# A change to a kernel

A Trainium2 kernel in raw Bass. Each change is traced through the code before it is run; then its result is given, and at the end why.

## The inputs

From the reference program:

~~~python
D_MODEL = 1024
BATCH = 1
SEQ = 1024
DEPTH = 1
GRID_W = 64
CTX_LEN = 256
HEAD_DIM = 64
A_HEADS = 8
A_KV_HEADS = 2
A_WINDOW = 128
A_BLOCK = 128
B_HEADS = 8
NA_MAX_KH = 8
NA_KW = 16
NA_ROW_BLOCK = 2
A_WIDTH = A_HEADS * HEAD_DIM
A_KV_WIDTH = A_KV_HEADS * HEAD_DIM
B_WIDTH = B_HEADS * HEAD_DIM
MIX_WIDTH = A_WIDTH + B_WIDTH
IN_COLS = A_WIDTH + 2 * A_KV_WIDTH + 3 * B_WIDTH
FFN_HIDDEN = -(-8 * D_MODEL // (3 * 256)) * 256
N_MOD = 6
ROPE_BASE = 10000.0
EPS = 1e-6
CHUNK = 64
D_MIX = D_MODEL
D_A = D_MIX // 2
D_B = D_MIX - D_A
A_HEADS_2 = 4
A_HEAD_DIM = D_A // A_HEADS_2
B_HEADS_2 = 4
B_DK = D_B // 2
B_DV = D_B
B_HEAD_K = B_DK // B_HEADS_2
B_HEAD_V = B_DV // B_HEADS_2
B_GATE_RANK = 16
B_GATE_TAU = 16.0
D_FF = 4 * D_MODEL
D_IN = 2 * D_A + 2 * B_DK + 2 * B_DV + B_GATE_RANK
_drawn_inputs = setup_inputs
def setup_inputs(seed=0):
    out = dict(first_inputs(seed))
    for name, value in second_inputs(seed + 1).items():
        if name != "x":
            out[name + "_2"] = value
    return out
def setup_inputs(seed=0):
    import zlib
    import numpy as np
    out = dict(_drawn_inputs(seed))
    spreads = {}
    factors = {'norm1_g': 4.218,
     'qn_a': 8.0,
     'kn_a': 8.0,
     'sink_a': 8.0,
     'qn_b': 8.0,
     'kn_b': 8.0,
     'rpb_b': 8.0,
     'on_a': 3.521,
     'on_b': 3.519,
     'norm2_g': 2.826,
     'gmlp_ln_g_2': 19.262,
     'gmlp_ln_b_2': 45.446,
     'gla_out_g_2': 10.122,
     'gmlp_bs_2': 8.0,
     'gmlp_out_g_2': 6.361,
     'post_mix_g_2': 2.957,
     'pre_ff_g_2': 2.773,
     'post_ff_g_2': 3.1}
    for name, (base, spread) in spreads.items():
        noise = np.random.default_rng([zlib.crc32(name.encode()), seed]).standard_normal(out[name].shape)
        drawn = base * np.exp(spread * noise) if base else spread * noise
        out[name] = __import__('jax').numpy.asarray(drawn.astype(out[name].dtype))
    for name, factor in factors.items():
        out[name] = (out[name] * factor).astype(out[name].dtype)
    return out
~~~

## The kernel

This version passes the check below. Parts that the changes do not touch are left out, as marked.

~~~python
from contextlib import ExitStack
import numpy as np
import concourse.bass as bass
from concourse import mybir
F32 = mybir.dt.float32
F32R = mybir.dt.float32r
ALU = mybir.AluOpType
ACT = mybir.ActivationFunctionType
AX_X = mybir.AxisListType.X
ds = bass.ds
P = 128
D = 1024
S = 1024
CTX = 256
# ... lines 15 to 17 left out
HD = 64
A_KV = 128
AW = 512
KVW = A_KV + AW
GRID = 64
PN = 256
# ... lines 24 to 28 left out
PAIRS = 4
RB = 31
NE = 14
NI = 9
# ... lines 33 to 35 left out
def bcast(ap, axis, n):
    shape = list(ap.shape)
    return ap.unsqueeze(axis).broadcast_to(shape[:axis] + [n] + shape[axis:])
def program(nc, t, out):
    BASE, TOP = 16512, 229344
    place = [BASE]
    def at(name, shape, dt, offset):
        return nc.alloc_sbuf_tensor_at(name, [P] + shape, dt, offset=offset)
    def region(size):
        offset = place[0]
# ... lines 46 to 53 left out
    ident = fixed("ident", [P])
# ... lines 55 to 58 left out
    neg_sink = fixed("neg_sink", [8])
    row_mask = fixed("row_mask", [NI])
    col_mask = fixed("col_mask", [GRID])
# ... lines 62 to 74 left out
    ring = region(40 * 1024)
    ht = region(64 * 1024)
# ... lines 77 to 85 left out
    xn = at("xn", [2, D], F32, xnr)
# ... lines 87 to 92 left out
    q_nat = at("q_nat", [NT, D], F32, nat)
    k_off = nat + NT * D * 4
    v_off = k_off + 10 * KVW * 4
    k_nat = at("k_nat", [10, KVW], F32, k_off)
    v_nat = at("v_nat", [10, KVW], F32, v_off)
    mod_1 = at("mod_1", [4, D], F32, k_off)
# ... lines 99 to 105 stand in the diff
    prob_t = [at("prob_t0", [2, 7 * P], F32, ring + 13440), at("prob_t1", [2, 7 * P], F32, xnr)]
    edge = at("edge", [2, NE, GRID], F32, ring + 20608)
# ... lines 108 to 121 stand in the diff
    norm2 = at("norm2", [D], F32, rope_at)
    rpb_pad = nc.dram_tensor("rpb_pad", [RPAD + 8 * RPH + RPAD], F32, kind="Internal").ap()
    RPL = RPAD + 8 * RPH + RPAD
    rpb_skew = nc.dram_tensor("rpb_skew", [GRID * (RPL + 1)], F32, kind="Internal").ap()
    mod_dram = nc.dram_tensor("mod_dram", [4, D], F32, kind="Internal").ap()
    ctx = ExitStack()
    with ctx:
        ps = ctx.enter_context(nc.psum_tensor("ps", [P, 8, 512], F32))
# ... lines 130 to 132 left out
        def early(name):
            early_sems.append(nc.alloc_semaphore(name=name))
            return early_sems[-1]
# ... lines 136 to 143 left out
        cond_done = early("cond_done")
        part_done, part_evac, mod_done, mod_added = early("part_done"), early("part_evac"), early("mod_done"), early("mod_added")
        w_landed, w_landed_2, w_hi_done, w_lo_done = sem("w_landed"), sem("w_landed_2"), sem("w_hi_done"), sem("w_lo_done")
# ... lines 147 to 149 left out
        dense_done, dense_evac = sem("dense_done"), sem("dense_evac")
        hsum_done, hms_done, hrs_done = early("hsum_done"), early("hms_done"), early("hrs_done")
        modb_in, neg_done = early("modb_in"), early("neg_done")
        hn_done, hg_done, roped = early("hn_done"), early("hg_done"), early("roped")
# ... lines 154 to 165 stand in the diff
        T_C, T_X, T_O, T_Z, T_M = 0, 2, 10, 18, 26
        def panel_of(w, col):
            return w[0].rearrange("(k p) n -> p k n", p=P)[:, :, col:col + PN] if isinstance(col, int) else \
                w[0].rearrange("(k p) n -> p k n", p=P)[:, :, ds(col, PN)]
# ... lines 170 to 174 left out
        def load_weights(sp, p, source, dst=None):
            if isinstance(p, int) and p in SECOND:
                if p > 1:
                    sp.wait_ge(w_lo_done, p - 1)
                sp.dma_start(stage_2[:, :].rearrange("p (k n) -> p k n", k=KT), source).then_inc(w_landed_2, 16)
                return
            if isinstance(p, int) and p - 1 in SECOND:
                sp.wait_ge(w_lo_done, p - 1)
            elif not isinstance(p, int) or p > 0:
                sp.wait_ge(w_lo_done, p)
            sp.dma_start(stage_up() if dst is None else dst, source).then_inc(w_landed, 16)
# ... lines 186 to 213 left out
        def norm_tile(pool, j, before, width, groups=1):
            cols = slice(groups * j, groups * j + groups)
# ... lines 216 to 240 left out
        def turn_tile(pe, j, b, before, bank0=4, step=2):
# ... lines 242 to 250 left out
        def turned_hi(act, j, b, before, bank0=4, at=0, step=2):
# ... lines 252 to 254 left out
        def turned_lo(dve, j, b, before, bank0=4, at=0, step=2):
            dve.wait_ge(th_done, before + j + 1)
            dve.tensor_tensor(tile_cols(ht_lo, j + at), turned(b, bank0, step), tile_cols(ht_hi, j + at).bitcast(F32), ALU.subtract).then_inc(tl_done, 1)
        def norms_pool(pool, n, before, width, groups=1, shift=None, shifts=0):
# ... lines 259 to 269 left out
        def turn_act(act, n, before, used, at=0):
# ... lines 271 to 275 left out
        def turn_dve(dve, n, before, source, gain, shifted=False, at=0):
# ... lines 277 to 286 left out
        def panel_used(p):
            if p < P_X:
                return dense_done, NC * (p + 1)
            if p < P_O:
                return dense_done, D_X + NT * (p - P_X + 1)
            return dense_done, D_O + NT * (p - P_O + 1)
# ... lines 293 to 302 left out
        def rows_pe(pe, p, slot, tiles, tiles_before, d0, lag=4, at=0, bank_of=None, weights=None):
# ... lines 304 to 306 left out
            for j in range(tiles):
# ... lines 308 to 310 left out
                bank = (bank_of or bank_of_row)(j)
# ... lines 312 to 322 left out
        X_PANELS = [("q", 0, PN, 0, True), ("q", PN, PN, 0, True), ("k", 0, A_KV, 1, True),
# ... lines 324 to 326 left out
        C_PANELS = [("k", 0, A_KV, 1, False), ("k", A_KV, PN, 3, False), ("k", A_KV + PN, PN, 3, False),
                    ("v", A_KV, PN, None, False), ("v", A_KV + PN, PN, None, False)]
        D_X = NC * len(C_PANELS)
        D_O = D_X + NT * len(X_PANELS)
# ... lines 331 to 338 left out
        def heads_act(act, panel, p_next, tiles, t0, d0, sq0):
            kind, col, width, gain, _ = panel
            if p_next is not None:
                split_hi(act, p_next, p_next % 2)
            for j, b in each_tile(act, tiles):
                act.wait_ge(dense_done, d0 + 1)
                act.wait_ge(dense_done, d0 + j + 1)
                bank = ps[:, b, 0:PN]
                if kind == "v":
                    act.activation(row_tile(v_nat, t0 + j, col, PN), bank, ACT.Copy).then_inc(dense_evac, 1)
# ... lines 349 to 355 stand in the diff
        def row_tile(nat, j, col, width):
            if isinstance(j, int):
                return nat[:, j, col:col + width]
# ... lines 359 to 364 stand in the diff
            dve.wait_ge(hrs_done, n + 1)
            dve.tensor_tensor(rows, rows, bcast(hrs[:, 0:tiles, 0:panel[2] // HD], 3, HD), ALU.mult).then_inc(hn_done, 1)
        def heads_dve(dve, panel, before, p_next, tiles, t0, d0, sq0, n, mods=None):
            if p_next is not None:
                split_lo(dve, p_next, p_next % 2)
            if before is not None:
                heads_scale(dve, before, tiles, t0, n - 1)
            kind, col, width, gain, _ = panel
            for j in range(tiles):
                if kind != "v":
# ... lines 375 to 397 left out
        def pool_gains(pool, panel, tiles, t0, n):
            kind, col, width, gain, turn = panel
            H = width // HD
            rows = head_rows(panel, tiles, t0)
# ... lines 402 to 407 left out
            for g in range(0, tiles, 4):
# ... lines 409 to 413 left out
                part = rows[:, g:g + 4]
# ... lines 415 to 425 left out
        ROPED = 6 * 2 * 3
# ... lines 427 to 445 left out
        def modx_dve_row(dve, m):
            dve.wait_ge(modx_b, m + 1)
            dve.wait_ge(modb_in, 16 * (m + 1))
# ... lines 449 to 500 stand in the diff
        def pool_c(pool):
            for j in range(2):
                norm_tile(pool, j, T_X, D)
            for j in range(2):
                shift_tile(pool, j, NC, shift_x)
            for s, turns in enumerate(TURNS):
# ... lines 507 to 538 left out
        def dve_c(dve):
# ... lines 540 to 547 left out
            last, n = None, 0
            for s, turns in enumerate(TURNS):
                if s < 4:
                    turn(turns[0])
                heads_dve(dve, C_PANELS[s], last, s + 1, NC, NT, NC * s, NC * s, n)
                last, n = (C_PANELS[s], n + 1) if C_PANELS[s][0] != "v" else (None, n)
                for j in turns[1 if s < 4 else 0:]:
                    turn(j)
        A, B = 0, 1
# ... lines 557 to 562 stand in the diff
                return first, P * (last - first + 1), first - (n - 1)
            if n < 2:
                return 0, 8 * GRID, 7 - 2 * n - 1
            if n >= 6:
                return 4, 8 * GRID, 8 - 2 * n + 7 - 1
            return n - 2, NI * GRID, None
# ... lines 569 to 706 stand in the diff
                act.activation(probs_s[:, j, first:8 + CTX + width], masked_s[:, j, first:8 + CTX + width], ACT.Exp, bias=low,
                               scale=-1.0, accum_out=den[:, n % 2, j, 0:1]).then_inc(exp_done, 1)
                return
            act.activation(probs[:, j, 0:CTX], ps[:, 2 * j, 0:CTX], ACT.Exp, bias=low, scale=-1.0,
# ... lines 711 to 765 stand in the diff
                    dve.memset(small[:, j, 5:6], 0.0)
                dve.wait_ge(band_in, 16) if ph == A else dve.wait_ge(bias_in, 32)
                if ph == A:
                    scores, start = both[:, CTX:2 * CTX + width], small[:, j, 3:4]
                    at0 = 5 * P if n == 0 else 0
                    table = band[:, :, :].rearrange("p a n -> p (a n)")[:, at0:at0 + CTX + width]
                else:
# ... lines 773 to 792 stand in the diff
            if not isinstance(u, int) or u > 0:
                dve.wait_ge(dn_step, u)
            total = den[:, n % 2, :, 0]
            if not joined(ph, n):
                dve.tensor_reduce(dsum[:, :], den[:, n % 2, :, 0:2], AX_X, ALU.add)
                dve.drain()
                total = dsum[:, :]
            if not isinstance(u, int) or u > 1:
                dve.wait_ge(on_evac, u - 1)
            dve.reciprocal(rden[:, n % 2, :], total).then_inc(dn_step, 1)
        def dve_o(dve, ph, i, n):
            u = unit(ph, i, n)
            dve.wait_ge(pv_done, u + 1)
            if not isinstance(u, int) or u > 0:
                dve.wait_ge(on_done, u)
            dve.tensor_copy(o_t[:, :], ps[:, 7, 0:P]).then_inc(ot_evac, 1)
        def dve_on(dve, ph, i, n):
# ... lines 810 to 884 stand in the diff
            sp.dma_start(rpb_pad[RPAD:RPAD + 8 * RPH].unsqueeze(0), flat).then_inc(pad_done, 16)
            sp.dma_start(rpb_pad[0:RPAD].unsqueeze(0), zero_row[0:1, :]).then_inc(pad_done, 16)
            sp.dma_start(rpb_pad[RPAD + 8 * RPH:].unsqueeze(0), zero_row[0:1, :]).then_inc(pad_done, 16)
            sp.wait_ge(pad_done, 48)
            sp.dma_start(rpb_skew.rearrange("(c n) -> c n", c=GRID)[:, 0:RPL],
                         bass.AP(rpb_pad.tensor, 0, [[0, GRID], [1, RPL]])).then_inc(skewed, 16)
            sp.wait_ge(dense_done, D_O)
# ... lines 892 to 898 stand in the diff
            sp.wait_ge(modx_stored, 256)
        @block.sync
        def _(sp):
            sp.dma_start(cond[:, 0, :], t["c"][0].rearrange("(p k) -> p k", k=KT)).then_inc(cond_in, 16)
            sp.dma_start(cond[:, 1, :], t["c_ctx"].rearrange("(p k) -> p k", k=KT)).then_inc(cond_in, 16)
            sp.dma_start(ident[:, :], t["k_ident"]).then_inc(pe_consts_in, 16)
# ... lines 905 to 917 left out
            for j in range(NT):
                sp.dma_start(q_nat[:, j, :], t["x"][0, j * P:(j + 1) * P, :]).then_inc(x_in[j], 16)
# ... lines 920 to 934 left out
        def _(pool):
# ... lines 936 to 941 left out
        def _(pe):
# ... lines 943 to 976 left out
        def _(act):
# ... lines 978 to 984 left out
            act_c(act)
            for n, panel in enumerate(X_PANELS[:8]):
                heads_act(act, panel, P_X + n + 1, NT, 0, D_X + NT * n, 6 + NT * n)
# ... lines 988 to 995 stand in the diff
        def _(dve):
            dve.memset(ps[:, 0:2, 0:PN], 0.0).then_inc(banks_clear, 1)
            for j in range(8):
# ... lines 999 to 1005 left out
                for d in range(2):
                    dst = mod_1[:, 2 * d + j // 4, (j % 4) * PN:(j % 4 + 1) * PN]
                    dve.tensor_tensor(dst, ps[:, 2 + d, 0:PN], dst, ALU.add).then_inc(mod_added, 1)
            dve.wait_ge(mod_added, 16)
            dve.scalar_tensor_tensor(out=gain_c, in0=gain_c, scalar=1.0, in1=norm1[:, :], op0=ALU.add, op1=ALU.mult).then_inc(mod_added, 1)
            for j in range(NC):
# ... lines 1012 to 1015 left out
                dve.tensor_tensor(xn[:, j, :], xn[:, j, :], shift_c, ALU.add).then_inc(xn_done, 1)
# ... lines 1017 to 1027 left out
            last = None
            for q, panel in enumerate(X_PANELS):
# ... lines 1030 to 1033 left out
                last, n = (panel, n + 1) if panel[0] != "v" else (None, n)
# ... lines 1035 to 1048 left out
        LOOK = 5
# ... lines 1050 to 1052 left out
        def seven(tag, n, kinds, w_up, w_down, rows_at, t_at, act_at, s_at, side_at, tiny_at, first=None):
# ... lines 1054 to 1093 left out
            rows = at(f"{tag}_rows", [NT, D], F32, rows_at)
# ... lines 1095 to 1112 left out
            def late_block(part, g, j):
                cols = slice(j * P, (j + 1) * P)
# ... lines 1115 to 1351 left out
            U = [at(f"{tag}_u{c}", [512], F32, ht + 2048 * od[c]) for c in range(n)]
            V = [at(f"{tag}_v{c}", [512], F32, ht + 2048 * ev[c]) for c in range(n)]
# ... lines 1354 to 1622 left out
        def merge_act(act):
            for j in range(NT):
# ... lines 1625 to 1627 left out
                for g in range(2):
                    last = act.activation(junk[:, g * AW:(g + 1) * AW], q_nat[:, j, g * AW:(g + 1) * AW], ACT.Square,
                                          accum_out=sumsq[:, 2 * j + g:2 * j + g + 1])
                last.then_inc(ss_done, 1)
# ... lines 1632 to 1636 left out
            for j in range(NT):
                act.wait_ge(merged, 3 * NT + j + 1)
                f1.square_row(act, j, q_nat[:, j, :])
                if 3 <= j < 7:
                    act.wait_ge(dense_done, D_O + 3 * NT + j - 3 + 1)
                    f1.row_hi(act, j - 3)
            act.wait_ge(dense_done, D_O + 4 * NT)
            act.wait_ge(x1_stored, 16 * NT)
            blocks_act(act, f1)
        def merge_dve(dve):
            dve.wait_ge(on_in, 32)
            def scale_groups(j, b):
                dve.wait_ge(rs_done, T_O + j + 1)
# ... lines 1650 to 1657 stand in the diff
            with dve.Fori(1, NT // 2) as i:
                for b in range(2):
                    turned_lo(dve, 2 * i + b - 2, b, T_O)
                    scale_groups(2 * i + b, b)
            split_lo(dve, P_O, 0)
# ... lines 1663 to 1666 left out
            dve.scalar_tensor_tensor(out=mod_2[:, 2, :], in0=mod_2[:, 2, :], scalar=1.0, in1=norm2[:, :],
                                     op0=ALU.add, op1=ALU.mult).then_inc(gain2_done, 1)
            def merge(p, j):
                n, cols = NT * p + j, slice(p * PN, (p + 1) * PN)
                dve.wait_ge(dense_done, D_O + n + 1)
                if n >= 2:
                    dve.wait_ge(merged, n - 1)
                dve.tensor_tensor(tmp[:, n % 2, :], ps[:, j % 4, 0:PN], mod_2[:, 0, cols], ALU.mult).then_inc(dense_evac, 1)
                dve.wait_ge(dense_evac, D_O + n + 1)
                if p == 0:
                    dve.wait_ge(x_in[j], 32)
                dve.tensor_tensor(q_nat[:, j, cols], q_nat[:, j, cols], tmp[:, n % 2, :], ALU.add).then_inc(merged, 1)
# ... lines 1679 to 1715 left out
        def load_x1(sp, m):
            j, h, _ = x2_part(m)
# ... lines 1718 to 1770 left out
        def swiglu_dve(dve):
            def finish(m):
                j, h, part = x2_part(m)
# ... lines 1774 to 1820 left out
        VW = D // 2
        KW = D // 4
        RANK = 16
# ... lines 1824 to 1878 left out
        def roots(pool, total, n_done, done_sem, step, ms, rs, width, calls=0):
# ... lines 1880 to 1971 left out
        GH = 4
        CH = 64
# ... lines 1974 to 2458 left out
    P=128
# ... lines 2460 to 2501 left out
~~~

## The check

Each version is built for the chip and then run in the instruction-level simulator with its race detector on. The run must end, and the outputs must be finite and agree with the reference within bounds. A version can fail by a data race, a semaphore race, a deadlock, NaN or inf, wrong values, a read of memory that it has not written, or a refusal by the build. The simulator fills memory that was never written with NaN and refuses most reads of bytes that still belong to an earlier tile.

## Change 1, to the kernel above

~~~diff
--- before.py
+++ after.py
@@ -99,7 +99,7 @@
     norm1 = at("norm1", [D], F32, v_off)
     ctx_in = at("ctx_in", [NC, D], F32, v_off + 4096)
     shift_x, gain_x, shift_c, gain_c = (mod_1[:, j, :] for j in range(4))
-    kt = at("kt", [10, S + CTX], F32R, ht)
+    kt = at("kt", [5, 2, S + CTX], F32R, ht)
     probs_s = at("probs", [2, 8 + CTX + NI * GRID], F32, ring)
     masked_s = at("masked", [2, 8 + CTX + NI * GRID], F32, ring + 6720)
     probs, masked = probs_s[:, :, 8:], masked_s[:, :, 8:]
@@ -108,14 +108,11 @@
     inner = at("inner", [2, CTX + NI * GRID], F32, ring + 27776)
     o_t = at("o_t", [P], F32, ring + 34432)
     small = at("small", [2, 8], F32, ring + 34944)
-    v_pair = at("v_pair", [10, P], F32, ring + 35008)
     den = at("den", [2, 2, 4], F32, ring + 40128)
     dsum = at("dsum", [2], F32, ring + 40192)
     rden = at("rden", [2, 2], F32, ring + 40224)
     band = at("band", [9, P], F32, ht + 59392)
-    q_split = at("q_split", [2, 2, 2, P], F32, ht + 51200)
-    q_t = at("q_t", [2, 2, 2, P], F32R, ht + 55296)
-    k_split = [at(f"k_split{i}", [10, P], F32, ring + x) for i, x in enumerate((0, 5120, 10240, 24576))]
+    q_t = at("q_t", [2, 2, 4 * P], F32R, ht + 51200)
     raw_bias = at("raw_bias", [8, RPW], F32, k_off)
     mod_2 = at("mod_2", [3, D], F32, k_off + 32768)
     on_ab = at("on_ab", [D], F32, k_off)
@@ -154,12 +151,12 @@
         skewed, pad_done, bias_in = early("skewed"), early("pad_done"), early("bias_in")
         mod2_landed, modx_part, modx_q, modx_row, modx_b, modx_out, modx_stored = (
             early(x) for x in ("mod2_landed", "modx_part", "modx_q", "modx_row", "modx_b", "modx_out", "modx_stored"))
-        ks_hi, ks_lo, kt_tr, kt_a, kt_v = early("ks_hi"), early("ks_lo"), early("kt_tr"), early("kt_a"), early("kt_v")
+        kt_tr, kt_hi, kt_lo = early("kt_tr"), early("kt_hi"), early("kt_lo")
         band_in = early("band_in")
-        (qs_step, qt_done, qt_ready, s_done, min_done, exp_done, pt0_done, pt1_done, pt0_evac, pt1_evac, vp_ready,
+        (qt_done, qh_done, ql_done, s_done, min_done, exp_done, pt_done, pa_evac, pb_evac,
          pv_done, ot_evac, on_done, on_evac, dn_step, tab_done) = (early(x) for x in (
-             "qs_step", "qt_done", "qt_ready", "s_done", "min_done", "exp_done", "pt0_done", "pt1_done",
-             "pt0_evac", "pt1_evac", "vp_ready", "pv_done", "ot_evac", "on_done", "on_evac", "dn_step", "tab_done"))
+             "qt_done", "qh_done", "ql_done", "s_done", "min_done", "exp_done", "pt_done", "pa_evac", "pb_evac",
+             "pv_done", "ot_evac", "on_done", "on_evac", "dn_step", "tab_done"))
         P_C, P_X, P_O = 0, 5, 14
         P_Z = 18
         P_M = P_Z + 10
@@ -349,7 +346,11 @@
                     continue
                 if width < PN:
                     act.activation(row_tile(v_nat, t0 + j, 0, A_KV), ps[:, b, A_KV:PN], ACT.Copy)
-                act.activation(row_tile(q_nat if kind == "q" else k_nat, t0 + j, col, width), ps[:, b, 0:width], ACT.Copy)
+                if kind == "q" and col < AW:
+                    act.activation(row_tile(q_nat, t0 + j, 0, AW).rearrange("p (i j d) -> p i j d", j=2, d=HD)[:, :, col // PN, :],
+                                   ps[:, b, 0:width].rearrange("p (i d) -> p i d", d=HD), ACT.Copy)
+                else:
+                    act.activation(row_tile(q_nat if kind == "q" else k_nat, t0 + j, col, width), ps[:, b, 0:width], ACT.Copy)
                 if not (isinstance(j, int) and sq0 + j < 2):
                     act.wait_ge(hsum_done, sq0 + j - 1)
                 act.activation(hsq[:, b % 2, 0:width], ps[:, b, 0:width], ACT.Square).then_inc(dense_evac, 1)
@@ -359,6 +360,8 @@
             return nat[:, ds(j, 1), col:col + width].squeeze(1)
         def head_rows(panel, tiles, t0):
             kind, col, width, _, _ = panel
+            if kind == "q" and col < AW:
+                return q_nat[:, t0:t0 + tiles, 0:AW].rearrange("p t (i j d) -> p t i j d", j=2, d=HD)[:, :, :, col // PN, :]
             return (q_nat if kind == "q" else k_nat)[:, t0:t0 + tiles, col:col + width].rearrange("p t (h d) -> p t h d", d=HD)
         def heads_scale(dve, panel, tiles, t0, n):
             rows = head_rows(panel, tiles, t0)
@@ -449,52 +452,35 @@
             if m:
                 dve.wait_ge(modx_stored, 16 * m)
             dve.tensor_tensor(mod_row[0:1, :], ps[0:1, 5, 0:PN], mod_b[0:1, :], ALU.add).then_inc(modx_row, 1)
+        def turned_keys(j):
+            b = 2 * (j % 3)
+            return ps[:, b:b + 2, :].rearrange("p a n -> p (a n)")[:, 0:5 * P].rearrange("p (h n) -> p h n", n=P)
         def keys_pe(pe):
+            pe_turn_q(pe, 0, 0, 0)
             pe.wait_ge(dense_evac, D_O)
+            pe.wait_ge(modx_row, 16)
             for j in range(10):
-                pe.wait_ge(ks_lo, j + 1)
-                if j >= 2:
-                    pe.wait_ge(kt_a, j - 1)
-                    pe.wait_ge(kt_v, j - 1)
-                for h in range(10):
-                    mm = pe.transpose(ps[:, 3 * (j % 2) + h // 4, (h % 4) * P:(h % 4 + 1) * P], k_split[j % 4][:, h, :], ident[:, :])
+                if j >= 3:
+                    pe.wait_ge(kt_lo, j - 2)
+                for h in range(5):
+                    col = A_KV + P * h if h < 4 else 0
+                    mm = pe.transpose(ps[:, 2 * (j % 3) + h // 4, (h % 4) * P:(h % 4 + 1) * P], k_nat[:, j, col:col + P], ident[:, :])
                 mm.then_inc(kt_tr, 1)
-        def key_hi(act, j):
-            if j == 0:
-                act.wait_ge(w_lo_done, P_O)
-                act.wait_ge(*panel_used(P_O - 2))
-                act.wait_ge(hg_done, 10)
-                act.wait_ge(roped, ROPED)
-            if j >= 4:
-                act.wait_ge(kt_tr, j - 3)
-            act.activation(k_split[j % 4][:, :, 0:HD].bitcast(F32R),
-                           row_tile(k_nat, j, 0, KVW).rearrange("p (h d) -> p h d", d=HD), ACT.Copy).then_inc(ks_hi, 1)
         def keys_act(act):
+            act.wait_ge(*panel_used(P_O - 1))
+            act_q(act, 0, 0, 0)
             for j in range(10):
                 act.wait_ge(kt_tr, j + 1)
-                act.activation(kt[:, 0:4, j * P:(j + 1) * P], ps[:, 3 * (j % 2), :].rearrange("p (h n) -> p h n", n=P), ACT.Copy)
-                act.activation(kt[:, 8:10, j * P:(j + 1) * P], ps[:, 3 * (j % 2) + 2, 0:2 * P].rearrange("p (h n) -> p h n", n=P),
-                               ACT.Copy).then_inc(kt_a, 1)
-                if j + 4 < 10:
-                    key_hi(act, j + 4)
+                act.activation(kt[:, :, 0, j * P:(j + 1) * P], turned_keys(j), ACT.Copy).then_inc(kt_hi, 1)
         def keys_dve(dve):
-            def lo(j):
-                dve.wait_ge(ks_hi, j + 1)
-                dve.tensor_tensor(k_split[j % 4][:, :, HD:P], row_tile(k_nat, j, 0, KVW).rearrange("p (h d) -> p h d", d=HD),
-                                  k_split[j % 4][:, :, 0:HD], ALU.subtract).then_inc(ks_lo, 1)
-            dve.wait_ge(hg_done, 10)
-            dve.wait_ge(roped, ROPED)
-            for j in range(4):
-                lo(j)
+            dve_q(dve, 0, 0, 0)
             for j in range(10):
-                dve.wait_ge(kt_tr, j + 1)
-                dve.tensor_copy(kt[:, 4:8, j * P:(j + 1) * P], ps[:, 3 * (j % 2) + 1, :].rearrange("p (h n) -> p h n", n=P)).then_inc(kt_v, 1)
-                if j + 4 < 10:
-                    lo(j + 4)
+                dve.wait_ge(kt_hi, j + 1)
+                dve.tensor_tensor(kt[:, :, 1, j * P:(j + 1) * P], turned_keys(j), kt[:, :, 0, j * P:(j + 1) * P].bitcast(F32),
+                                  ALU.subtract).then_inc(kt_lo, 1)
         def pool_x(pool):
             for q, panel in enumerate(X_PANELS[:7]):
                 pool_heads(pool, panel, NT, 0, 3 + q, 6 + NT * (q + 1))
-            attention_pool(pool)
         C_AT = NT - NC
         TILE_OF = 2
         TURNS = [(0, 1), (2, 3), (4,), (5,), (6, 7)]
@@ -557,6 +543,8 @@
         NB = NT
         def unit(ph, i, n):
             return 32 * ph + NB * i + n
+        def quad(ph, i, n):
+            return 8 * ph + 2 * i + n // 4
         def local(ph, n):
             if ph == A:
                 first, last = max(n - 1, 0), min(n + 1, NT - 1)
@@ -569,138 +557,127 @@
         def chunks(ph, n):
             first, width, _ = local(ph, n)
             return [(NT, P), (NT + 1, P)] + [(first + c, min(P, width - c * P)) for c in range((width + P - 1) // P)]
-        def late_groups(ph, i, n, j=0):
-            if ph == A:
-                return 12 * i + 2 * max(0, min(n, 7) - 1) + (j if 1 <= n <= 6 else 0)
-            return 48 + 16 * i + 2 * n + j
         def joined(ph, n):
             return ph == A or 2 <= n < 6
-        def late(ph, n):
-            return len(chunks(ph, n)) > 4
-        def after(i, n, k):
-            return (i, n + k) if n + k < NB else (i + 1, n + k - NB)
-        def before(i, n):
-            return (i, n - 1) if n else (i - 1, NB - 1)
-        def keys_of(ph, i, j, a, width):
+        def following(ph, i, n):
+            if n + 1 < NB:
+                return ph, i, n + 1
+            if isinstance(i, int) and i == PAIRS - 1:
+                return (B, 0, 0) if ph == A else None
+            return ph, i + 1, 0
+        def preceding(ph, i, n):
+            if n:
+                return ph, i, n - 1
+            if isinstance(i, int) and i == 0:
+                return (A, PAIRS - 1, NB - 1) if ph == B else None
+            return ph, i - 1, NB - 1
+        def next_quad(ph, i, n):
+            if n < 4:
+                return ph, i, 4
+            return following(ph, i, NB - 1)
+        def pair_cols(ph, i, n):
+            return q_nat[:, n, ds(AW * ph + P * i, P)]
+        def keys_of(ph, i, j, part, a, width):
+            rows = slice(HD * j, HD * j + HD)
             if ph == A:
-                h = i // 2
+                return kt[rows, 4, part, a:a + width]
+            if isinstance(i, int):
+                return kt[rows, i, part, a:a + width]
+            return kt[rows, ds(i, 1), part, a:a + width].squeeze(1)
+        def pe_turn_q(pe, ph, i, n):
+            g = quad(ph, i, n)
+            if isinstance(g, int) and g == 0:
+                pe.wait_ge(roped, ROPED)
+                pe.wait_ge(hg_done, 10)
             else:
-                h = 2 + 2 * i + j
-            if isinstance(h, int):
-                return kt[:, h, a:a + width]
-            return kt[:, ds(h, 1), a:a + width].squeeze(1)
-        def pe_turn_q(pe, ph, i, n):
-            u = unit(ph, i, n)
-            pe.wait_ge(qs_step, u + 1)
-            if not isinstance(u, int) or u > 0:
-                pe.wait_ge(qt_ready, u)
-            for j in range(2):
-                for o in range(2):
-                    mm = pe.transpose(ps[:, 6, (2 * j + o) * P:(2 * j + o + 1) * P], q_split[:, n % 2, j, o, :], ident[:, :])
+                pe.wait_ge(ql_done, g)
+            for b in range(4):
+                mm = pe.transpose(ps[:, 6, b * P:(b + 1) * P], pair_cols(ph, i, n + b), ident[:, :])
             mm.then_inc(qt_done, 1)
-        def pe_scores(pe, ph, i, n, j):
+        def pe_scores(pe, ph, i, n):
             u = unit(ph, i, n)
             first, width, _ = local(ph, n)
-            pe.wait_ge(qt_ready, u + 1)
-            if True:
-                if isinstance(u, int) and u == 0:
-                    if True:
-                        pe.wait_ge(kt_a, 10)
-                        pe.wait_ge(kt_v, 10)
-                else:
-                    pe.wait_ge(exp_done, 2 * u - 1 + j)
-                parts = [(ps[:, 2 * j, 0:CTX], S, CTX)]
-                if ph == A:
-                    parts = [(ps[:, 2 * j, CTX:2 * CTX], S, CTX)]
-                    parts.append((ps[:, 2 * j + 1, 0:width], first * P, width))
-                else:
-                    parts.append((ps[:, 2 * j, CTX:2 * CTX], first * P, 256))
-                    parts.append((ps[:, 2 * j + 1, 0:width - 256], first * P + 256, width - 256))
-                for dst, a, w in parts:
-                    for o in range(2):
-                        mm = pe.matmul(dst, q_t[:, n % 2, j, o, :], keys_of(ph, i, j, a, w), start=(o == 0), stop=(o == 1))
-                mm.then_inc(s_done, 1)
+            pe.wait_ge(ql_done, quad(ph, i, n) + 1)
+            if isinstance(u, int) and u == 0:
+                pe.wait_ge(kt_hi, 10)
+                pe.wait_ge(kt_lo, 10)
+            elif joined(*preceding(ph, i, n)[0::2]):
+                pe.wait_ge(min_done, 2 * u)
+            else:
+                pe.wait_ge(exp_done, 2 * u)
+            if ph == A:
+                parts = [(0, CTX, S, CTX), (1, 0, first * P, width)]
+            else:
+                parts = [(0, 0, S, CTX), (0, CTX, first * P, 256), (1, 0, first * P + 256, width - 256)]
+            for bank, at0, a, w in parts:
+                for m, (x, y) in enumerate(((0, 0), (0, 1), (1, 0))):
+                    for j in range(2):
+                        mm = pe.matmul(ps[:, 2 * j + bank, at0:at0 + w], q_t[HD * j:HD * j + HD, n // 4, x, (n % 4) * P:(n % 4 + 1) * P],
+                                       keys_of(ph, i, j, y, a, w), start=(m == 0), stop=(m == 2))
+            mm.then_inc(s_done, 1)
         def pe_turn_p(pe, ph, i, n, j):
             u = unit(ph, i, n)
-            every = chunks(ph, n)
             pe.wait_ge(exp_done, 2 * u + j + 1)
-            if not isinstance(u, int) or 2 * u + j > 0:
-                pe.wait_ge(pt0_evac, 2 * u + j)
-            for c, (_, rows) in enumerate(every[:4]):
-                mm = pe.transpose(ps[0:rows, 4, c * P:(c + 1) * P], probs[:, j, c * P:c * P + rows], ident[:, :])
-            mm.then_inc(pt0_done, 1)
-            if late(ph, n):
-                g = late_groups(ph, i, n, j)
-                if not isinstance(g, int) or g > 0:
-                    pe.wait_ge(pt1_evac, g)
-                for c, (_, rows) in enumerate(every[4:]):
-                    mm = pe.transpose(ps[0:rows, 5, c * P:(c + 1) * P], probs[:, j, (4 + c) * P:(4 + c) * P + rows], ident[:, :])
-                mm.then_inc(pt1_done, 1)
+            if j:
+                pe.wait_ge(pa_evac, u + 1)
+            elif not isinstance(u, int) or u > 0:
+                pe.wait_ge(pb_evac, u)
+            for c, (_, rows) in enumerate(chunks(ph, n)):
+                mm = pe.transpose(ps[0:rows, 4 + c // 4, (c % 4) * P:(c % 4 + 1) * P], probs[:, j, c * P:c * P + rows], ident[:, :])
+            mm.then_inc(pt_done, 1)
         def pe_values(pe, ph, i, n):
             u = unit(ph, i, n)
-            pe.wait_ge(pt0_evac, 2 * u + 2)
-            if late(ph, n):
-                pe.wait_ge(pt1_evac, late_groups(ph, i, n) + 2)
-            pe.wait_ge(vp_ready, 4 * ph + i + 1)
+            pe.wait_ge(pa_evac, u + 1)
+            pe.wait_ge(pb_evac, u + 1)
             if not isinstance(u, int) or u > 0:
                 pe.wait_ge(on_evac, u)
             every = chunks(ph, n)
             for c, (tile, rows) in enumerate(every):
                 for j in range(2):
-                    mm = pe.matmul(ps[HD * j:HD * j + HD, 7, 0:P], v_pair[0:rows, tile, HD * j:HD * j + HD],
+                    col = HD * j if ph == A else A_KV + P * i + HD * j
+                    mm = pe.matmul(ps[HD * j:HD * j + HD, 7, 0:P], v_nat[0:rows, tile, col:col + HD],
                                    prob_t[n % 2][0:rows, j, c * P:(c + 1) * P], start=(c == 0), stop=(c == len(every) - 1))
             mm.then_inc(pv_done, 1)
         def pe_turn_o(pe, ph, i, n):
             pe.wait_ge(ot_evac, unit(ph, i, n) + 1)
             pe.transpose(ps[:, 7, P:2 * P], o_t[:, :], ident[:, :]).then_inc(on_done, 1)
         def attention_pe(pe):
+            pe_scores(pe, A, 0, 0)
             for ph in (A, B):
-                pe_turn_q(pe, ph, 0, 0)
-                pe_turn_q(pe, ph, 0, 1)
-                pe_scores(pe, ph, 0, 0, 0)
-                pe_scores(pe, ph, 0, 0, 1)
-                def pair(i, first, last):
+                def pair(i, ph=ph):
                     for n in range(NB):
-                        ahead, behind = not (last and n + 1 >= NB), not (first and n == 0)
+                        ahead, behind = following(ph, i, n), preceding(ph, i, n)
+                        if ahead:
+                            pe_scores(pe, *ahead)
                         pe_turn_p(pe, ph, i, n, 0)
-                        if ahead:
-                            pe_scores(pe, ph, *after(i, n, 1), 0)
                         if behind:
-                            pe_values(pe, ph, *before(i, n))
-                        if not (last and n + 2 >= NB):
-                            pe_turn_q(pe, ph, *after(i, n, 2))
+                            pe_values(pe, *behind)
+                        if n % 4 == 1 and next_quad(ph, i, n):
+                            pe_turn_q(pe, *next_quad(ph, i, n))
                         pe_turn_p(pe, ph, i, n, 1)
-                        if ahead:
-                            pe_scores(pe, ph, *after(i, n, 1), 1)
                         if behind:
-                            pe_turn_o(pe, ph, *before(i, n))
-                each_pair(pe, ph, pair)
-                pe_values(pe, ph, PAIRS - 1, NB - 1)
-                pe_turn_o(pe, ph, PAIRS - 1, NB - 1)
-        def each_pair(eng, ph, pair):
-            pair(0, True, False)
+                            pe_turn_o(pe, *behind)
+                for i in range(PAIRS):
+                    pair(i)
+            pe_values(pe, B, PAIRS - 1, NB - 1)
+            pe_turn_o(pe, B, PAIRS - 1, NB - 1)
+        def each_pair(eng, pair):
+            pair(0)
             with eng.Fori(1, PAIRS - 1) as i:
-                pair(i, False, False)
-            pair(PAIRS - 1, False, True)
+                pair(i)
+            pair(PAIRS - 1)
         def act_q(act, ph, i, n):
-            u = unit(ph, i, n)
-            act.wait_ge(qt_done, u + 1)
-            if not isinstance(u, int) or u >= 2:
-                act.wait_ge(s_done, 2 * u - 2)
-            act.activation(q_t[:, n % 2, :, :, :].rearrange("p a b n -> p (a b n)"), ps[:, 6, :], ACT.Copy).then_inc(qt_ready, 1)
+            g = quad(ph, i, n)
+            act.wait_ge(qt_done, g + 1)
+            if not isinstance(g, int) or g >= 2:
+                act.wait_ge(s_done, 4 * (g - 1))
+            act.activation(q_t[:, n // 4, 0, :], ps[:, 6, :], ACT.Copy).then_inc(qh_done, 1)
         def act_exp(act, ph, i, n, j):
             u = unit(ph, i, n)
             _, width, _ = local(ph, n)
             act.wait_ge(min_done, 2 * u + j + 1)
             if not isinstance(u, int) or u > 0:
-                pi, pn = (i, n - 1) if n else (i - 1, NB - 1)
-                pp = ph
-                if n == 0 and isinstance(i, int) and i == 0:
-                    pp, pi = A, PAIRS - 1
-                if late(pp, pn):
-                    act.wait_ge(pt1_done, late_groups(pp, pi, pn, j) + 1)
-                else:
-                    act.wait_ge(pt0_done, 2 * u - 1 + j)
+                act.wait_ge(pt_done, 2 * u - 1 + j)
             low = small[:, j, 2:3]
             if joined(ph, n):
                 first = 7 if ph == A else 8
@@ -711,55 +688,46 @@
                            accum_out=den[:, n % 2, j, 0:1])
             act.activation(probs[:, j, CTX:CTX + width], masked[:, j, 0:width], ACT.Exp, bias=low, scale=-1.0,
                            accum_out=den[:, n % 2, j, 1:2]).then_inc(exp_done, 1)
-        def act_p(act, ph, i, n, j):
-            if not late(ph, n):
-                return
+        def turned_p(ph, n):
+            cols = P * len(chunks(ph, n))
+            return cols, ps[:, 4:6, :].rearrange("p a n -> p (a n)")[:, 0:cols]
+        def act_p(act, ph, i, n):
             u = unit(ph, i, n)
-            act.wait_ge(pt1_done, late_groups(ph, i, n, j) + 1)
+            act.wait_ge(pt_done, 2 * u + 1)
             if not isinstance(u, int) or u > 1:
                 act.wait_ge(pv_done, u - 1)
-            cols = P * (len(chunks(ph, n)) - 4)
-            act.activation(prob_t[n % 2][:, j, 4 * P:4 * P + cols], ps[:, 5, 0:cols], ACT.Copy).then_inc(pt1_evac, 1)
-        def act_v(act, ph, i):
-            if ph == B or not isinstance(i, int) or i > 0:
-                act.wait_ge(pv_done, NB)
-                act.wait_ge(pv_done, 32 * ph + NB * i)
-            if ph == A:
-                col = (i // 2) * HD
-                for j in range(2):
-                    ins = act.activation(v_pair[:, :, HD * j:HD * j + HD], v_nat[:, :, ds(col, HD)], ACT.Copy)
-            else:
-                ins = act.activation(v_pair[:, :, :], v_nat[:, :, ds(A_KV + P * i, P)], ACT.Copy)
-            ins.then_inc(vp_ready, 1)
+            cols, source = turned_p(ph, n)
+            act.activation(prob_t[n % 2][:, 0, 0:cols], source, ACT.Copy).then_inc(pa_evac, 1)
         def attention_act(act):
+            act_exp(act, A, 0, 0, 0)
+            act_exp(act, A, 0, 0, 1)
             for ph in (A, B):
-                act_q(act, ph, 0, 0)
-                act_q(act, ph, 0, 1)
-                act_exp(act, ph, 0, 0, 0)
-                act_exp(act, ph, 0, 0, 1)
-                def pair(i, first, last):
+                def pair(i, ph=ph):
                     for n in range(NB):
+                        ahead = following(ph, i, n)
+                        act_p(act, ph, i, n)
                         for j in range(2):
-                            act_p(act, ph, i, n, j)
-                            if not (last and n + 1 >= NB):
-                                act_exp(act, ph, *after(i, n, 1), j)
-                            if j == 0 and not (last and n + 2 >= NB):
-                                act_q(act, ph, *after(i, n, 2))
-                        if n == 0:
-                            act_v(act, ph, i)
-                each_pair(act, ph, pair)
+                            if ahead:
+                                act_exp(act, *ahead, j)
+                        if n % 4 == 1 and next_quad(ph, i, n):
+                            act_q(act, *next_quad(ph, i, n))
+                each_pair(act, pair)
+        def dve_q(dve, ph, i, n):
+            dve.wait_ge(qh_done, quad(ph, i, n) + 1)
+            dve.tensor_tensor(q_t[:, n // 4, 1, :], ps[:, 6, :], q_t[:, n // 4, 0, :].bitcast(F32), ALU.subtract).then_inc(ql_done, 1)
         def dve_min(dve, ph, i, n, j):
             u = unit(ph, i, n)
             first, width, at0 = local(ph, n)
+            dve.wait_ge(s_done, u + 1)
+            if not isinstance(u, int) or u > 0:
+                dve.wait_ge(exp_done, 2 * u - 1 + j)
             if ph == A and n == 0:
-                dve.drain()
-                dve.wait_ge(s_done, 2 * u + j + 1)
-                dve.tensor_copy(small[:, j, 3:4], neg_sink[:, ds(2 * i + j, 1)])
-                dve.tensor_copy(masked_s[:, j, 7:8], neg_sink[:, ds(2 * i + j, 1)])
+                head = ds(i + 4 * j, 1)
+                dve.tensor_copy(small[:, j, 3:4], neg_sink[:, head])
+                dve.tensor_copy(masked_s[:, j, 7:8], neg_sink[:, head])
                 dve.drain()
             both = ps[:, 2 * j:2 * j + 2, :].rearrange("p a n -> p (a n)")
             if joined(ph, n):
-                dve.wait_ge(s_done, 2 * u + j + 1)
                 if ph == B:
                     dve.wait_ge(tab_done, 4 * (i + 1))
                 if not isinstance(i, int):
@@ -773,20 +741,20 @@
                     scores, start, table = both[:, 0:CTX + width], BIG, inner[:, j, :]
                 out = masked[:, j, 0:CTX + width]
             else:
-                dve.wait_ge(s_done, 2 * u + j + 1)
-                dve.wait_ge(tab_done, 4 * (i + 1))
+                dve.wait_ge(tab_done, 4 * i + 2)
                 dve.tensor_reduce(small[:, j, 0:1], ps[:, 2 * j, 0:CTX], AX_X, ALU.min)
                 dve.drain()
                 dve.wait_ge(bias_in, 32)
                 scores, start, out = both[:, CTX:CTX + width], small[:, j, 0:1], masked[:, j, 0:width]
                 table = edge[:, j, at0:at0 + 8, :].rearrange("p a n -> p (a n)")
             dve.tensor_tensor_reduce(out, scores, table, 1.0, start, ALU.add, ALU.min, small[:, j, 2:3]).then_inc(min_done, 1)
-        def dve_p(dve, ph, i, n, j):
+        def dve_p(dve, ph, i, n):
             u = unit(ph, i, n)
-            dve.wait_ge(pt0_done, 2 * u + j + 1)
+            dve.wait_ge(pt_done, 2 * u + 2)
             if not isinstance(u, int) or u > 1:
                 dve.wait_ge(pv_done, u - 1)
-            dve.tensor_copy(prob_t[n % 2][:, j, 0:4 * P], ps[:, 4, :]).then_inc(pt0_evac, 1)
+            cols, source = turned_p(ph, n)
+            dve.tensor_copy(prob_t[n % 2][:, 1, 0:cols], source).then_inc(pb_evac, 1)
         def dve_sums(dve, ph, i, n):
             u = unit(ph, i, n)
             dve.wait_ge(exp_done, 2 * u + 2)
@@ -810,75 +778,52 @@
             u = unit(ph, i, n)
             dve.wait_ge(on_done, u + 1)
             dve.wait_ge(dn_step, u + 1)
-            dst = q_nat[:, n, ds(AW * ph + P * i, P)].rearrange("p (h d) -> p h d", d=HD)
-            dve.tensor_tensor(dst, ps[:, 7, P:2 * P].rearrange("p (h d) -> p h d", d=HD),
+            dve.tensor_tensor(pair_cols(ph, i, n).rearrange("p (h d) -> p h d", d=HD), ps[:, 7, P:2 * P].rearrange("p (h d) -> p h d", d=HD),
                               bcast(rden[:, n % 2, :], 2, HD), ALU.mult).then_inc(on_evac, 1)
-        def dve_tables(dve, i):
-            for j in range(2):
-                if j == 0:
-                    dve.wait_ge(bias_in, 32)
-                    dve.wait_ge(min_done, 64 + 16 * i)
-                h = 2 * i + j
-                row = raw_bias[:, ds(h, 1), 0:GRID].squeeze(1)
-                windows = bass.AP(row.tensor, row.offset, [list(row.ap[0]), [RB, NE], [1, GRID]])
-                dve.scalar_tensor_tensor(out=edge[:, j, :, :], in0=windows, scalar=-1.0, in1=bcast(col_mask[:, :], 1, NE),
-                                         op0=ALU.mult, op1=ALU.add).then_inc(tab_done, 1)
-            for j in range(2):
-                dve.wait_ge(tab_done, 4 * i + 1 + j)
-                dve.tensor_tensor(inner[:, j, CTX:].rearrange("p (r c) -> p r c", c=GRID), edge[:, j, 2:2 + NI, :], bcast(row_mask[:, :], 2, GRID),
-                                  ALU.add).then_inc(tab_done, 1)
+        def dve_edge(dve, i, j):
+            if j == 0:
+                dve.wait_ge(bias_in, 32)
+                dve.wait_ge(min_done, 64 + 16 * i)
+            h = 2 * i + j
+            row = raw_bias[:, ds(h, 1), 0:GRID].squeeze(1)
+            windows = bass.AP(row.tensor, row.offset, [list(row.ap[0]), [RB, NE], [1, GRID]])
+            dve.scalar_tensor_tensor(out=edge[:, j, :, :], in0=windows, scalar=-1.0, in1=bcast(col_mask[:, :], 1, NE),
+                                     op0=ALU.mult, op1=ALU.add).then_inc(tab_done, 1)
+        def dve_inner(dve, i, j):
+            dve.wait_ge(tab_done, 4 * i + 2 + j)
+            dve.tensor_tensor(inner[:, j, CTX:].rearrange("p (r c) -> p r c", c=GRID), edge[:, j, 2:2 + NI, :], bcast(row_mask[:, :], 2, GRID),
+                              ALU.add).then_inc(tab_done, 1)
         def attention_dve(dve):
+            dve.memset(inner[:, :, 0:CTX], 0.0)
+            dve_min(dve, A, 0, 0, 0)
+            dve_min(dve, A, 0, 0, 1)
             for ph in (A, B):
-                if ph == B:
-                    dve.memset(inner[:, :, 0:CTX], 0.0)
-                    dve_tables(dve, 0)
-                dve_min(dve, ph, 0, 0, 0)
-                dve_min(dve, ph, 0, 0, 1)
-                def pair(i, first, last):
+                def pair(i, ph=ph):
                     for n in range(NB):
-                        ahead, behind = not (last and n + 1 >= NB), not (first and n == 0)
-                        if ph == B and n == NB - 1 and ahead:
-                            dve_tables(dve, i + 1)
-                        dve_p(dve, ph, i, n, 0)
+                        ahead, behind = following(ph, i, n), preceding(ph, i, n)
                         if ahead:
-                            dve_min(dve, ph, *after(i, n, 1), 0)
+                            dve_min(dve, *ahead, 0)
+                            dve_min(dve, *ahead, 1)
                         if behind:
-                            dve_o(dve, ph, *before(i, n))
-                        dve_p(dve, ph, i, n, 1)
-                        if ahead:
-                            dve_min(dve, ph, *after(i, n, 1), 1)
+                            dve_o(dve, *behind)
                         dve_sums(dve, ph, i, n)
+                        dve_p(dve, ph, i, n)
+                        if n % 4 == 2 and next_quad(ph, i, n):
+                            dve_q(dve, *next_quad(ph, i, n))
                         if behind:
-                            dve_on(dve, ph, *before(i, n))
-                each_pair(dve, ph, pair)
-                dve_o(dve, ph, PAIRS - 1, NB - 1)
-                dve_on(dve, ph, PAIRS - 1, NB - 1)
-        def pool_q(pool, ph, i, n):
-            u = unit(ph, i, n)
-            src = q_nat[:, n, ds(AW * ph + P * i, P)].rearrange("p (h d) -> p h d", d=HD)
-            dst = q_split[:, n % 2, :, :, :]
-            if not isinstance(u, int) or u >= 2:
-                pool.wait_ge(qt_done, 1)
-                pool.wait_ge(qt_done, u - 1)
-            else:
-                pool.wait_ge(roped, ROPED)
-                pool.wait_ge(dense_done, D_O)
-                pool.wait_ge(hg_done, 10)
-            pool.tensor_copy(dst[:, :, 0, 0:HD].bitcast(F32R), src)
-            pool.drain()
-            pool.tensor_tensor(dst[:, :, 0, HD:P], src, dst[:, :, 0, 0:HD], ALU.subtract)
-            pool.tensor_copy(dst[:, :, 1, HD:P], dst[:, :, 0, 0:HD])
-            pool.drain()
-            pool.tensor_copy(dst[:, :, 1, 0:HD], dst[:, :, 0, HD:P]).then_inc(qs_step, 1)
-        def attention_pool(pool):
-            for n in range(NB):
-                pool_q(pool, A, 0, n)
-            with pool.Fori(1, PAIRS) as i:
-                for n in range(NB):
-                    pool_q(pool, A, i, n)
-            with pool.Fori(0, PAIRS) as i:
-                for n in range(NB):
-                    pool_q(pool, B, i, n)
+                            dve_on(dve, *behind)
+                        if following(ph, i, NB - 1) and (ph == B or isinstance(i, int) and i == PAIRS - 1):
+                            heads = 0 if ph == A else i + 1
+                            if n == NB - 2:
+                                dve_edge(dve, heads, 0)
+                                dve_edge(dve, heads, 1)
+                            if n == NB - 1:
+                                dve_inner(dve, heads, 0)
+                        if ph == B and n == 0:
+                            dve_inner(dve, i, 1)
+                each_pair(dve, pair)
+            dve_o(dve, B, PAIRS - 1, NB - 1)
+            dve_on(dve, B, PAIRS - 1, NB - 1)
         def sync_attention(sp):
             sp.wait_ge(ready, 2)
             flat = t["rpb_b"].rearrange("a h r c -> (a h r c)").unsqueeze(0)
@@ -892,7 +837,7 @@
             sp.wait_ge(w_lo_done, P_O)
             sp.dma_start(band[:, :, :], t["k_band"]).then_inc(band_in, 16)
             sp.wait_ge(skewed, 16)
-            sp.wait_ge(ks_lo, 10)
+            sp.wait_ge(kt_tr, 10)
             for parity in range(2):
                 src = bass.AP(rpb_skew.tensor, RPAD + (1 - parity) * RB + RB // 2, [[RPL, GRID], [RPH, 8], [1, RPW]])
                 sp.dma_start(raw_bias[GRID * parity:GRID * parity + GRID, :, :], src).then_inc(bias_in, 16)
@@ -988,8 +933,6 @@
             for j in range(NT):
                 act.wait_ge(dense_done, D_X + NT * 8 + j + 1)
                 act.activation(v_nat[:, j, X_PANELS[8][1]:X_PANELS[8][1] + PN], ps[:, j % 4, 0:PN], ACT.Copy).then_inc(dense_evac, 1)
-                if j >= 4:
-                    key_hi(act, j - 4)
             keys_act(act)
             attention_act(act)
         @block.vector
@@ -1650,8 +1593,11 @@
                 dve.wait_ge(tr_done, T_O + j - 1)
                 for g in range(2):
                     root = rstd[:, 2 * j + g:2 * j + g + 1] if isinstance(j, int) else rstd[:, ds(2 * j + g, 1)]
-                    last = dve.scalar_tensor_tensor(out=xn[:, b, g * AW:(g + 1) * AW], in0=row_tile(q_nat, j, g * AW, AW),
-                                                    scalar=root, in1=on_ab[:, g * AW:(g + 1) * AW], op0=ALU.mult, op1=ALU.mult)
+                    source, gain, dst = row_tile(q_nat, j, g * AW, AW), on_ab[:, g * AW:(g + 1) * AW], xn[:, b, g * AW:(g + 1) * AW]
+                    if g == 0:
+                        source = source.rearrange("p (i j d) -> p j i d", j=2, d=HD)
+                        gain, dst = (x.rearrange("p (j i d) -> p j i d", j=2, d=HD) for x in (gain, dst))
+                    last = dve.scalar_tensor_tensor(out=dst, in0=source, scalar=root, in1=gain, op0=ALU.mult, op1=ALU.mult)
                 last.then_inc(xn_done, 1)
             for b in range(2):
                 scale_groups(b, b)
~~~

### Trace

1. Hunks in order.
- `kt` becomes `[5, 2, S + CTX]`. `v_pair`, `q_split`, `k_split` go, and `q_t` is `[2, 2, 4 * P]` at `ht + 51200`.
- The semaphores are replaced by `kt_hi/kt_lo`, `qh_done/ql_done`, `pt_done`, `pa_evac/pb_evac`.
- `heads_act` and `head_rows` interleave the A query heads as (i, j, d).
- Key turning uses banks 0-5 in pairs and drops the Pool work.
- The attention helpers cover PE, ACT and DVE, with banks 0-3 scores, 4-5 turned probabilities, 6 queries, 7 output.
- Table building is split into `dve_edge` and `dve_inner`. The raw_bias load waits on `kt_tr`.
- The `key_hi` calls are removed, and `scale_groups` un-interleaves group 0.

2. Space. `kt` is 5*2*1280*4 = 51200 bytes, the same as before. `q_t` is 2*2*512*4 = 8192 bytes, ending at ht + 59392, where `band` starts. Only removals occur in `ring`. Closed by these sums.

3. Head mapping. Query panel 0 holds heads 0-3 and goes to j=0; panel 1 holds heads 4-7 and goes to j=1. Pair i is thus heads i and i+4, with kv heads 0 and 1. `kt` slot 4 comes from `col = ... else 0`, with kv 0 on partitions 0-63 and kv 1 on 64-127. `keys_of` takes slot 4 and rows `HD*j`. Values use `col = HD * j`, and the sink is `ds(i + 4 * j, 1)`. For B, slot i comes from column 128 + 128i. All agree. In the norms, `hrs` is indexed by the four heads of a panel, matching axis i of `head_rows`.

4. Does the merge restore the order? `source.rearrange("p (i j d) -> p j i d")` against `dst` and `gain` viewed as `p (j i d) -> p j i d` puts head 4j+i in its natural place. The square sum is indifferent to order. Closed.

5. Start. `pe_turn_q(A,0,0)` waits `roped` 36 and `hg_done` 10, so queries and keys are final. It writes bank 6. `keys_act` waits for dense_done D_O before writing `q_t` over `ht`; `dve_q` follows `qh_done`. `keys_pe` waits for `dense_evac` and `modx_row` 16, covering banks 0-3 and 5. Key j uses banks 2*(j%3) and the next. For j=3 the wait is kt_lo 1, and for j=9 it is kt_lo 7; both name the last reader of that bank pair. Scores then wait kt_hi 10 and kt_lo 10.

6. Score operands. Contraction is over 64 partitions at start 0 or 64. The Trainium skill's TensorE page places these in different row tiles, and its PSUM page forbids two row tiles in one bank at once. j=0 writes banks 0/1 and j=1 writes banks 2/3, so they are disjoint. In B, bank 0 holds two groups, but the (0, CTX) group starts after the first one's `m == 2`, so clearing bits harms nothing. Products are hi·hi, hi·lo and lo·hi; the missing lo·lo is a second-order residue.

7. Score reuse. For u joined, `pe_scores(u+1)` waits `min_done` 2u+2; exp reads only `masked` in SBUF. For B n=0,1,6,7, ACT reads bank 2j directly, and the wait is `exp_done` 2u+2. `preceding(...)[0::2]` yields (ph, n), including (A, 7) at the phase change. Closed.

8. Probabilities. PE turn_p(u,0) waits pb_evac u, and turn_p(u,1) waits pa_evac u+1. ACT reads after pt_done 2u+1 and DVE after 2u+2. exp(u+1, j) waits pt_done 2u+1+j before overwriting `probs`. `prob_t[n%2]` is rewritten after pv_done u-1, meaning values(u-2) finished. For B n=3 there are seven chunks and the last has 64 rows; the copy also reads ps[64:128, 5, 256:384]. The old copy of bank 5 read the same cells, and values use only `[0:rows]`. Whether these cells were written rests on the unprinted `turn_tile`, whose banks start at 4 and which fills tiles there. The old key transposes filled only columns 0:256 of bank 5, so the dependence is not new.

9. Cycle check at u. PE: scores(u+1), turn_p(u,0), values(u-1), turn_p(u,1), turn_o(u-1). ACT: act_p(u), exp(u+1,0), exp(u+1,1). DVE: min(u+1,0), min(u+1,1), o(u-1), sums(u), p(u), on(u-1). values(u-1) needs pa_evac u, pb_evac u and on_evac u-1, all from the previous trip. min(u+1,1) needs exp_done 2u+2, issued a trip earlier. turn_o(u-1) needs o(u-1), which precedes p(u). on(u-1) needs turn_o(u-1), after turn_p(u,1). For u=0 the `behind` items vanish; for u=63 the `ahead` items do and the tail handles unit 63. No cycle.

10. Queries. At n=1, g=2i+1: PE waits ql_done 2i+1, ACT waits s_done 8i, and DVE subtracts at n=2. scores(n=4) are issued at n=3 and wait ql_done 2i+2. At n=5, g=2i+2 and s_done 8i+4 suffices for quad 2i, last user of that half. `on` writes `q_nat` only for units whose queries were already turned. Closed.

11. Tables. Per heads i, tab_done gives edge 4i+1 and 4i+2, inner 4i+3 and 4i+4. `dve_edge` at n=6 of the preceding pair waits min_done 64+16i, exactly all previous units, and min(n=7) was issued at the start of that trip. min(B,i,0) waits 4i+2; joined min(n=2) is issued at n=1 and waits 4i+4, with `dve_inner(i,1)` issued at n=0. The rewrite of `edge` follows mins that waited 4(i+1), so inner reads are over.

12. Scratch. `masked[j]` and `small[j]` are rewritten after exp_done 2u-1+j, replacing the removed leading drain. After the sink copies, `dve.drain()` remains. The memset of `inner[:, :, 0:CTX]` follows `dve_q`'s wait, hence D_O, and several drains precede its first read. `rden` is guarded by on_evac u-1.

13. Longer life of `v_nat`. Values now read `v_nat` until unit 63, where formerly `v_pair` was copied out at B pair 3, n=0. `mod_2` at k_off + 32768 lies inside `v_nat` (k_off + 25600 to 51200). What gates its load is left out. It names no deleted semaphore, and it had to follow the last `act_v`, itself gated by pv_done 56; a wait for the end of attention would cover the new reads. raw_bias starts in `k_nat`, whose last readers are the transposes, closed by `sp.wait_ge(kt_tr, 10)`. The second x load into `q_nat` is likewise gated in unprinted lines, with its writers unchanged in order.

14. Weighing. No printed line yields a fault. The riskiest new access is PE's late read of `v_nat` beneath `mod_2`, whose gate is unseen; the riskiest printed one is the reuse of banks 0-3 by early scores, closed by `min_done`/`exp_done` at 2u. The forecast is that the version passes, with a data race on `v_nat` as the remaining risk.

Verdict before the run: it passes the check (chance of passing: 74 in 100).

### Result

The version was refused by the build.

~~~text
AssertionError: scalar_tensor_tensor: in0 lowers to [[8192, 128], [64, 2], [128, 4], [1, 64]], which has 3 free dimensions of more than one element; the compiler back end takes at most two besides the partition dimension (contiguous dimensions merge: slice or rearrange the operand so that they do, or issue one scalar_tensor_tensor per outer index) (the compiler back end: "ScalarTensorTensor instruction requires 2D or 3D inputs")
  line 1913, in program: @block.vector
  line 1915, in _: merge_dve(dve)
  line 1603, in merge_dve: scale_groups(b, b)
  line 1600, in scale_groups: last = dve.scalar_tensor_tensor(out=dst, in0=source, scalar=root, in1=gain, op0=ALU.mult, op1=ALU.mult)
~~~

## Trying a fix

The message refuses `in0` of the `scalar_tensor_tensor` in `scale_groups`: partition step 8192, then `[64, 2]`, `[128, 4]`, `[1, 64]`. These are j, i and d of `source.rearrange("p (i j d) -> p j i d")`, the line that the change added for group 0. Stepping j by 64 outside i by 128 merges with neither neighbour, so three free dimensions remain where the instruction takes two. `gain` and `dst` are contiguous in j, i, d and merge. Step 4 checked the order of the heads but not the operand's rank. A repair must keep that order within two free dimensions: one instruction per j leaves `[128, 4], [1, 64]`. Changing the layout of `q_nat` instead would undo the paired queries. The other printed `scalar_tensor_tensor` calls have at most two free dimensions.

~~~diff
--- before.py
+++ after.py
@@ -1595,8 +1595,11 @@
                     root = rstd[:, 2 * j + g:2 * j + g + 1] if isinstance(j, int) else rstd[:, ds(2 * j + g, 1)]
                     source, gain, dst = row_tile(q_nat, j, g * AW, AW), on_ab[:, g * AW:(g + 1) * AW], xn[:, b, g * AW:(g + 1) * AW]
+                    parts = [(dst, source, gain)]
                     if g == 0:
                         source = source.rearrange("p (i j d) -> p j i d", j=2, d=HD)
                         gain, dst = (x.rearrange("p (j i d) -> p j i d", j=2, d=HD) for x in (gain, dst))
-                    last = dve.scalar_tensor_tensor(out=dst, in0=source, scalar=root, in1=gain, op0=ALU.mult, op1=ALU.mult)
+                        parts = [(dst[:, h, :, :], source[:, h, :, :], gain[:, h, :, :]) for h in range(2)]
+                    for to, rows, scale in parts:
+                        last = dve.scalar_tensor_tensor(out=to, in0=rows, scalar=root, in1=scale, op0=ALU.mult, op1=ALU.mult)
                 last.then_inc(xn_done, 1)
             for b in range(2):
~~~

Each j slice of group 0 has two free dimensions, 4 by 64, in all three operands, and group 1 keeps its flat form. The two writes cover disjoint halves of the 512 columns. `last` is still group 1's instruction, so `xn_done` rises once per tile. No space is added. The refusal came before any simulation, so a race or an unseen gate, chiefly the load of `mod_2` over `v_nat`, may still show; that keeps the chance moderate. Chance of passing: 73 in 100.

The patched version passed the check.

The run confirms the cause: with one instruction per j for group 0 the build accepts the kernel and the check passes, though the patched version was not run on a chip. The patch cures the fault. It adds no wait, and the paired layout of `q_nat` stays; it gives up only the single instruction for group 0. The feared fault at `mod_2` over `v_nat` did not show in this check.

## Why change 1 failed

The rule comes from the build's message: besides the partition dimension, a `scalar_tensor_tensor` operand may keep at most two free dimensions of more than one element once contiguous ones are merged. Two neighbours merge only where the outer step equals the inner step times its count. Before the change `in0` was `row_tile(q_nat, j, g * AW, AW)`, one contiguous run of 512 columns, which kept these lines within the limit.

On a chip. The build refuses this version, so no program exists and nothing reaches a chip.

The trace in hindsight. Step 4 went wrong. It quoted `source.rearrange("p (i j d) -> p j i d")`, checked that head 4j+i lands in its natural place, and ended with "Closed". The value mapping is right, but the step assumed that the instruction could take the pattern. Writing out each dimension's step and count from the printed line would have shown that nothing merges.

Step 14 was false where it said that no printed line yields a fault, since the refused `scalar_tensor_tensor` call and the `rearrange` that gives its `in0` are both printed. Its forecast of a pass was wrong with it. It ranked the late read of `v_nat` as the main risk. The patched version keeps that read, and its check met no race there. The sums in steps 2, 5, 10 and 11 hold on a recount.

To carry over. When an operand of `scalar_tensor_tensor` gets a new access pattern, for example by a permuting `rearrange`, list each free dimension's step and count, merge the contiguous ones, and check that at most two of more than one element remain, apart from checking that the values land in the right place.
